# A change to a kernel

A Trainium2 kernel in raw Bass. Each change is traced through the code before it is run; then its result is given, and at the end why.

## The inputs

From the reference program:

~~~python
D_MODEL = 1024
BATCH = 1
SEQ = 512
DEPTH = 1
D_MIX = D_MODEL
A_HEADS = 8
A_HEAD_DIM = 64
A_WIDTH = A_HEADS * A_HEAD_DIM
IDX_HEADS = 8
IDX_DIM = 32
TOPK_MAX = 256
B_HEADS = 8
B_NOPE_DIM = 64
B_ROPE_DIM = 32
B_V_DIM = 64
B_WIDTH = B_HEADS * B_V_DIM
Q_LORA = 256
KV_LORA = 128
ROPE_THETA = 10000.0
Q_BLOCK = 128
DEEPNORM_ALPHA = (2 * DEPTH) ** 0.25
DEEPNORM_BETA = (8 * DEPTH) ** -0.25
LN_EPS = 1e-5
RMS_EPS = 1e-6
IN_SPLITS = (A_WIDTH, A_WIDTH, A_WIDTH, A_WIDTH, IDX_HEADS * IDX_DIM, IDX_DIM, IDX_HEADS,
             Q_LORA, KV_LORA, B_ROPE_DIM, B_WIDTH)
D_IN = sum(IN_SPLITS)
kernel_name = "hymba_dsa_mla_deepnorm_layer"
_drawn_inputs = setup_inputs
def setup_inputs(seed: int = 0) -> dict:
    key = jax.random.key(seed)
    ks = jax.random.split(key, 10)
    x = jax.random.normal(ks[0], (BATCH, SEQ, D_MODEL), jnp.float32)
    positions = jnp.broadcast_to(jnp.arange(SEQ, dtype=jnp.int32), (BATCH, SEQ))
    col_scale = jnp.concatenate([
        jnp.ones((2 * A_WIDTH,), jnp.float32),
        jnp.full((A_WIDTH,), DEEPNORM_BETA, jnp.float32),
        jnp.ones((D_IN - 3 * A_WIDTH,), jnp.float32)])
    w_in = jax.random.normal(ks[1], (DEPTH, D_MODEL, D_IN), jnp.float32) * (D_MODEL ** -0.5) * col_scale
    q_norm_g = 1.0 + 0.01 * jax.random.normal(ks[2], (DEPTH, Q_LORA), jnp.float32)
    w_uq = jax.random.normal(ks[3], (DEPTH, Q_LORA, B_HEADS * (B_NOPE_DIM + B_ROPE_DIM)), jnp.float32) * (Q_LORA ** -0.5)
    kv_norm_g = 1.0 + 0.01 * jax.random.normal(ks[4], (DEPTH, KV_LORA), jnp.float32)
    ukv_scale = jnp.concatenate([jnp.ones((B_NOPE_DIM,), jnp.float32),
                                 jnp.full((B_V_DIM,), DEEPNORM_BETA, jnp.float32)])
    w_ukv = (jax.random.normal(ks[5], (DEPTH, KV_LORA, B_HEADS, B_NOPE_DIM + B_V_DIM), jnp.float32)
             * (KV_LORA ** -0.5) * ukv_scale).reshape(DEPTH, KV_LORA, B_HEADS * (B_NOPE_DIM + B_V_DIM))
    w_out = jax.random.normal(ks[6], (DEPTH, D_MIX, D_MODEL), jnp.float32) * (D_MIX ** -0.5) * DEEPNORM_BETA
    ln_g = 1.0 + 0.01 * jax.random.normal(ks[7], (DEPTH, D_MODEL), jnp.float32)
    ln_b = 0.01 * jax.random.normal(ks[8], (DEPTH, D_MODEL), jnp.float32)
    return {"x": x, "positions": positions, "w_in": w_in, "q_norm_g": q_norm_g,
            "w_uq": w_uq, "kv_norm_g": kv_norm_g, "w_ukv": w_ukv, "w_out": w_out,
            "ln_g": ln_g, "ln_b": ln_b}
def setup_inputs(seed=0):
    import zlib
    import numpy as np
    out = dict(_drawn_inputs(seed))
    spreads = {}
    factors = {'q_norm_g': 8.0, 'w_uq': 3.33, 'kv_norm_g': 8.0, 'ln_g': 5.73, 'ln_b': 5.982}
    for name, (base, spread) in spreads.items():
        noise = np.random.default_rng([zlib.crc32(name.encode()), seed]).standard_normal(out[name].shape)
        drawn = base * np.exp(spread * noise) if base else spread * noise
        out[name] = __import__('jax').numpy.asarray(drawn.astype(out[name].dtype))
    for name, factor in factors.items():
        out[name] = (out[name] * factor).astype(out[name].dtype)
    return out
~~~

## The kernel

This version passes the check below. Parts that the changes do not touch are left out, as marked.

~~~python
import numpy as np
import concourse.bass as bass
from concourse import mybir
from contextlib import ExitStack
P = 128
SEQ, D_MODEL = 512, 1024
TT = SEQ // P
KT = D_MODEL // P
A_HEADS, A_DIM = 8, 64
A_WIDTH = A_HEADS * A_DIM
IDX_HEADS, IDX_DIM = 8, 32
TOP_K = min(256, SEQ // 4)
B_HEADS, NOPE, ROPE_D, V_DIM = 8, 64, 32, 64
B_QK = NOPE + ROPE_D
Q_LORA, KV_LORA = 256, 128
QL_T = Q_LORA // P
ALPHA = 2 ** 0.25
LN_EPS, RMS_EPS = 1e-5, 1e-6
BANK = 512
FREQ_A, FREQ_B = A_DIM // 2, ROPE_D // 2
NFREQ = FREQ_A + FREQ_B
NEG = -3.0e38
TAKEN = -3.3e38
def build(nc, x, xT, positions, freqs, w_in, q_norm_g, w_uq, kv_norm_g, w_ukv, w_out, ln_g, ln_b, out):
    f32, f32r, i32 = mybir.dt.float32, mybir.dt.float32r, mybir.dt.int32
    ACT, ALU = mybir.ActivationFunctionType, mybir.AluOpType
    c0 = 4 * A_WIDTH
    N_IDX = IDX_HEADS * IDX_DIM + IDX_DIM + IDX_HEADS
    N_LAT = Q_LORA + KV_LORA + ROPE_D
    GROUPS = [(c0, N_IDX), (c0 + N_IDX, N_LAT), (0, BANK), (A_WIDTH, BANK), (2 * A_WIDTH, BANK),
              (3 * A_WIDTH, BANK), (c0 + N_IDX + N_LAT, BANK)]
    G_IDX, G_LAT, G_Q, G_K, G_V, G_GA, G_GB = range(7)
    NG = len(GROUPS)
# ... lines 34 to 37 left out
    LOADS = [(w_in_v[:, 2 * q:2 * q + 2, c:c + n], n) for c, n in GROUPS for q in range(KT // 2)]
    C_UQN = 2 * len(LOADS)
    LOADS.append((w_uq_v[:, :, 0:B_HEADS * NOPE], B_HEADS * NOPE))
    C_UQP = 2 * len(LOADS)
    LOADS.append((w_uq_v[:, :, B_HEADS * NOPE:B_HEADS * B_QK], B_HEADS * ROPE_D))
    C_UKN = 2 * len(LOADS)
    C_UKV = C_UKN + 1
    LOADS.append((w_ukv_v, BANK))
    C_OUT = 2 * len(LOADS)
    LOADS += [(w_out_v[:, k], BANK) for k in range(KT)]
    NCHUNK = 2 * len(LOADS)
    RING = 8
    RPAIR = RING // 2
    def width(c):
        return LOADS[c // 2][1]
    ORDER = [3, 2, 1, 0]
    HEADS = A_HEADS
    NU_A = TT * HEADS
    NU = 2 * NU_A
    NPASS = 2 * TT
    def unit(u):
        v, h = divmod(u, HEADS)
        m = ORDER[v % TT]
        return v, m, h, (m + 1) * P
    O_AFTER = [NU_A + HEADS * (i + 1) + OT_AT - T_LAG for i in range(TT - 1)] + [NU]
    slots = []
    for u in range(NU + 1):
        if u < NU:
            slots.append(u)
        for i in range(TT):
            for b in range(2):
                if u == O_AFTER[i] + b * (i < TT - 1):
                    slots.append((i, b))
    OUT_AT = [NU_A + HEADS * (i + 1) + OT_AT + 2 for i in range(TT)]
    slot_of = {x: n for n, x in enumerate(slots)}
    base = -(-nc.sbuf_base // 64) * 64
    def sb(name, kib, shape, dt=f32):
        return nc.alloc_sbuf_tensor_at(name, shape, dt, offset=base + int(kib * 1024))
    x_hi = sb("x_hi", 0, [P, KT, SEQ], f32r)
    x_lo = sb("x_lo", 16, [P, KT, SEQ], f32r)
    qbT = sb("qbT", 0, [B_QK, B_HEADS, SEQ])
    kaT_swap = sb("kaT_swap", 16, [P, A_HEADS, SEQ], f32r)
    wo_lo_a = sb("wo_lo_a", 16, [P, KT // 2, 2, BANK], f32r)
    w_hi = sb("w_hi", 32, [P, RING, BANK], f32r)
    w_lo = sb("w_lo", 48, [P, RING, BANK], f32r)
    wo_hi = sb("wo_hi", 32, [P, KT, 2, BANK], f32r)
    w_raw = sb("w_raw", 64, [P, RING, BANK])
    qpe_tok = sb("qpe_tok", 76, [P, TT, B_HEADS * ROPE_D])
    x_res = sb("x_res", 64, [P, 2, D_MODEL])
    lng = sb("lng", 72, [P, D_MODEL])
    lnb = sb("lnb", 76, [P, D_MODEL])
    iqT = sb("iqT", 80, [P, IDX_HEADS, SEQ - P], f32r)
    ikT = sb("ikT", 92, [P, SEQ], f32r)
    latT_hi = sb("latT_hi", 80, [P, QL_T + 1, SEQ], f32r)
    latT_lo = sb("latT_lo", 86, [P, QL_T + 1, SEQ], f32r)
    oT0 = sb("oT0", 80, [P, 2, KT, P], f32r)
    o_norm = sb("o_norm", 92, [P, A_WIDTH])
    tmp = sb("tmp", 94, [P, 2, BANK])
    y = sb("y", 94, [P, D_MODEL])
    x_raw = sb("x_raw", 98, [P, KT, SEQ])
    iq_st = sb("iq_st", 98, [P, TT - 1, IDX_HEADS, 4, IDX_DIM])
    ik_st = sb("ik_st", 110, [P, TT, 4, IDX_DIM])
    q_st = sb("q_st", 98, [P, TT, A_HEADS, 2, A_DIM])
    kaT = sb("kaT", 98, [P, A_HEADS, SEQ], f32r)
    wo_lo_b = sb("wo_lo_b", 98, [P, KT // 2, 2, BANK], f32r)
    q_tok = sb("q_tok", 114, [P, TT, A_WIDTH])
    k_tok = sb("k_tok", 122, [P, TT, A_WIDTH])
    kbT = sb("kbT", 114, [B_QK, B_HEADS, SEQ])
    relu = sb("relu", 130, [P, 4, BANK])
    q_tmp = sb("q_tmp", 130, [P, 2, BANK])
    vb = sb("vb", 130, [P, TT, B_HEADS * V_DIM])
    idx_tok = sb("idx_tok", 138, [P, TT, N_IDX])
# ... lines 110 to 115 left out
    k_st = sb("k_st", 178, [P, TT, A_HEADS, 2, A_DIM])
    probs = sb("probs", 178, [P, NPROBS, BANK])
    trig_tmp = sb("trig_tmp", 178, [P, 2, 2 * TT * NFREQ])
    probsT = sb("probsT", 188, [P, 3, BANK])
    causal = sb("causal", 194, [P, SEQ])
    score = sb("score", 196, [P, (2 + 3 + 4) * P])
    trig = sb("trig", 200.5, [P, 2, TT, NFREQ])
    ident = sb("ident", 202, [P, P])
    kpe_tok = sb("kpe_tok", 202.5, [P, TT, ROPE_D])
    small = sb("small", 203, [P, 256])
    pos_i = sb("pos_i", 204, [P, TT], i32)
    freq_sb = sb("freq_sb", 204.25, [P, NFREQ])
    def wo_lo(k, half):
        return (wo_lo_a if k < KT // 2 else wo_lo_b)[:, k % (KT // 2), half]
    SCORE_AT = {1: 0, 2: 2 * P, 3: 5 * P}
    at = 0
    def col(n):
        nonlocal at
        at += n
        return small[:, at - n:at]
    pos_f, iw = col(TT), col(TT * IDX_HEADS)
    ssq, lat_r = col(2 * TT), col(2 * TT)
    gq, gkv = col(QL_T), col(1)
    top8 = col(8 * (TT - 1))
    neg_max, row_sum, rinv = col(8), col(NU), col(HEADS)
    stats, aggr, rstd = col(12), col(3), col(1)
    minus_half = col(2 * TT)
    with ExitStack() as ctx:
        ps = ctx.enter_context(nc.psum_tensor("ps", [P, 8, BANK], f32))
        acc, side = ps[:, 0:4], ps[:, 4:8]
        ps_o, ps_y, ps_s, ps_pT = ps[:, 0:2], ps[:, 2:4], ps[:, 4:6], ps[:, 6:8]
        def sem(name):
            return ctx.enter_context(nc.semaphore(name))
        x_loaded = [sem(f"x_loaded{i}") for i in range(5)]
        w_loaded = [sem(f"w_loaded{i}") for i in range(RPAIR)]
        pos_loaded, norm_g_loaded, ln_loaded = sem("pos_loaded"), sem("norm_g_loaded"), sem("ln_loaded")
        xres_loaded = [sem(f"xres_loaded{i}") for i in range(2)]
        kaT_swapped, kpe_copied, stored = sem("kaT_swapped"), sem("kpe_copied"), sem("stored")
        const_ready = sem("const_ready")
        x_hi_ready, x_lo_ready = sem("x_hi_ready"), sem("x_lo_ready")
# ... lines 156 to 173 left out
        scores_ready, masked_ready, probs_ready = sem("scores_ready"), sem("masked_ready"), sem("probs_ready")
        transposed, probsT_copied = sem("transposed"), sem("probsT_copied")
        pv_done = sem("pv_done")
        o_ps_read, o_ready = sem("o_ps_read"), sem("o_ready")
        oT_hi_ready, oT_lo_ready = sem("oT_hi_ready"), sem("oT_lo_ready")
        out_ps_ready, out_ps_read, y_ready = sem("out_ps_ready"), sem("out_ps_read"), sem("y_ready")
# ... lines 180 to 182 left out
        F_IQ, F_IK = 0, 2 * (TT - 1)
        F_LOGIT = F_IK + 1
        F_LAT = F_LOGIT + (TT - 1) * IDX_HEADS
        F_QT = F_LAT + QL_T + 1
        F_KT = F_QT + A_HEADS
        F_END = F_KT + A_HEADS
        A_QPE = NG * TT
        A_QN = A_QPE + TT
        A_KN = A_QN + 4
        A_VB = A_KN + 4
        A_END = A_VB + TT
        A_QPET, A_KPET = A_END + 2, A_END + 6
        def seen(n):
            return 2 * (n // 4)
        def last_seen(fills, bank):
            return seen([n for n in fills if n % 4 == bank][-1]) + 2
        ACC_LAST = [last_seen([*range(A_END), A_QPET, A_QPET + 1, A_KPET], b) for b in range(4)]
        SIDE_LAST = [last_seen(range(F_END), b) for b in range(4)]
        def wait_chunk_used(eng, c):
            g, k = divmod(c, KT)
            if k < KT - 1:
                eng.wait_ge(chunk_used, (KT - 1) * g + k + 1)
            else:
                eng.wait_ge(acc_ready, TT * (g + 1))
        def wait_tok(eng, g, m):
            eng.wait_ge(acc_read[m], 2 * (g + 1))
        def wait_wo_hi(eng, j):
            if j < RING:
                eng.wait_ge(wo_hi_ready, j + 1)
            else:
                eng.wait_ge(w_hi_ready, C_OUT + j - RING + 1)
        @block.sync
        def _(sp):
            def load(q):
                if q >= RPAIR and 2 * q < C_OUT + RING:
                    sp.wait_ge(w_lo_ready, 2 * (q - RPAIR) + 2)
                elif q >= RPAIR:
                    sp.wait_ge(w_lo_ready, C_OUT + q - RPAIR - C_OUT // 2 + 1)
                    sp.wait_ge(wo_lo_ready, q - RPAIR - C_OUT // 2 + 1)
                src, n = LOADS[q]
                s = 2 * (q % RPAIR)
                sp.dma_start(w_raw[:, s:s + 2, 0:n], src).then_inc(w_loaded[q % RPAIR], 16)
            xT_v = xT.rearrange("(k p) t -> p k t", p=P)
            for q, (a, b) in enumerate(((0, 1), (1, 2), (2, 4), (4, 6), (6, 8))):
                sp.dma_start(x_raw[:, a:b, :], xT_v[:, a:b, :]).then_inc(x_loaded[q], 16)
                if q >= 2:
                    load(q - 1)
                if q == 2:
                    sp.dma_start(pos_i[:, :], positions).then_inc(pos_loaded, 16)
                    sp.dma_start(freq_sb[:, :], freqs).then_inc(pos_loaded, 16)
            sp.dma_start(gq, q_norm_g).then_inc(norm_g_loaded, 16)
            sp.dma_start(gkv, kv_norm_g).then_inc(norm_g_loaded, 16)
            for q in range(RPAIR, C_OUT // 2):
                load(q)
            sp.wait_ge(acc_ready, NG * TT)
            for b in range(4):
                sp.wait_ge(side_read[b], SIDE_LAST[b])
            for a in range(2):
                sp.dma_start(kaT_swap[A_DIM * a:A_DIM * (a + 1)].bitcast(f32), kaT[A_DIM * (1 - a):A_DIM * (2 - a)].bitcast(f32)).then_inc(kaT_swapped, 16)
            sp.wait_ge(acc_ready, A_END + 2)
            for q in range(C_OUT // 2, C_OUT // 2 + RPAIR):
                load(q)
            sp.wait_ge(acc_read[2], ACC_LAST[2])
            sp.dma_start(kbT[NOPE:B_QK, 1:B_HEADS, :],
                         kbT[NOPE:B_QK, 0:1, :].broadcast_to([ROPE_D, B_HEADS - 1, SEQ])).then_inc(kpe_copied, 16)
            for q in range(C_OUT // 2 + RPAIR, len(LOADS)):
                load(q)
            sp.wait_ge(w_lo_ready, C_OUT + KT)
            sp.wait_ge(wo_lo_ready, KT)
            sp.dma_start(lng[:, :], ln_g.broadcast_to([P, D_MODEL])).then_inc(ln_loaded, 16)
            sp.dma_start(lnb[:, :], ln_b.broadcast_to([P, D_MODEL])).then_inc(ln_loaded, 16)
            for i in range(2):
                m = ORDER[i]
                sp.dma_start(x_res[:, i, :], x[m * P:(m + 1) * P, :]).then_inc(xres_loaded[i], 16)
            for i, m in enumerate(ORDER):
                for b in range(2):
                    cols = slice(BANK * b, BANK * (b + 1))
                    sp.wait_ge(y_ready, 2 * i + b + 1)
                    sp.dma_start(out[m * P:(m + 1) * P, cols], y[:, cols]).then_inc(stored, 16)
                if i + 2 < TT:
                    m2 = ORDER[i + 2]
                    sp.dma_start(x_res[:, i, :], x[m2 * P:(m2 + 1) * P, :]).then_inc(xres_loaded[i], 16)
            sp.wait_ge(stored, 32 * TT)
        @block.gpsimd
        def _(pool):
            pool.memset(warm[:, :], 0.0).then_inc(warm_ready, 1)
            pool.memset(causal[:, :], 0.0).then_inc(const_ready, 1)
            pool.memset(ident[:, :], 0.0).then_inc(const_ready, 1)
            pool.memset(minus_half, -0.5).then_inc(const_ready, 1)
            pool.wait_ge(const_ready, 3)
            pool.affine_select(out=causal[:, :], in_=causal[:, :], compare_op=ALU.is_ge, fill=NEG,
                               base=SEQ - P, pattern=[[-1, SEQ]], channel_multiplier=1).then_inc(const_ready, 1)
            pool.affine_select(out=ident[:, :], in_=ident[:, :], compare_op=ALU.not_equal, fill=1.0,
                               base=0, pattern=[[-1, P]], channel_multiplier=1).then_inc(const_ready, 1)
            def rotate_queries(m):
                wait_tok(pool, G_Q, m)
                if m == 0:
                    pool.wait_ge(trig_ready, 1)
                    pool.wait_ge(relu_used, (TT - 1) * IDX_HEADS)
                src, t1, t2 = (v.rearrange("p (h a f) -> p h a f", a=2, f=FREQ_A)
                               for v in (q_tok[:, m, :], q_tmp[:, 0, :], q_tmp[:, 1, :]))
                cos, sin = (trig[:, j, m, 0:FREQ_A].unsqueeze(1).broadcast_to([P, A_HEADS, FREQ_A]) for j in (1, 0))
                if m > 0:
                    pool.wait_ge(q_rotated, 2 * m)
                for a in range(2):
                    pool.tensor_tensor(t1[:, :, a], src[:, :, a], cos, ALU.mult).then_inc(q_step, 1)
                    pool.tensor_tensor(t2[:, :, a], src[:, :, 1 - a], sin, ALU.mult).then_inc(q_step, 1)
                pool.wait_ge(q_step, 4 * (m + 1))
                pool.tensor_tensor(src[:, :, 0], t1[:, :, 0], t2[:, :, 0], ALU.subtract).then_inc(q_rotated, 1)
                pool.tensor_tensor(src[:, :, 1], t1[:, :, 1], t2[:, :, 1], ALU.add).then_inc(q_rotated, 1)
            for c in range(C_OUT):
                n, s = width(c), c % RING
                pool.wait_ge(w_loaded[(c // 2) % RPAIR], 16 * (c // 2 // RPAIR + 1))
                pool.wait_ge(w_hi_ready, c + 1)
                pool.tensor_tensor(w_lo[:, s, 0:n], w_raw[:, s, 0:n], w_hi[:, s, 0:n], ALU.subtract).then_inc(w_lo_ready, 1)
                if c == KT * (G_Q + 1) - 1:
                    pool.wait_ge(const_ready, 5)
                    pool.wait_ge(lat_ms_ready, 1)
                    pool.tensor_tensor(lat_r, lat_r, minus_half, ALU.pow).then_inc(lat_rs_ready, 1)
                if c in Q_ROTATE_AT:
                    rotate_queries(Q_ROTATE_AT.index(c))
            for k in range(KT):
                c = C_OUT + 2 * k
                pool.wait_ge(w_loaded[(c // 2) % RPAIR], 16 * (c // 2 // RPAIR + 1))
                wait_wo_hi(pool, c - C_OUT)
                if k == 0:
                    pool.wait_ge(scores_ready, NU_A)
                pool.tensor_tensor(wo_lo(k, 0), w_raw[:, c % RING, :], wo_hi[:, k, 0], ALU.subtract).then_inc(w_lo_ready, 1)
            for i in range(TT):
                pool.wait_ge(var_ready, i + 1)
                pool.tensor_tensor(rstd, aggr[:, 2:3], minus_half[:, 0:1], ALU.pow).then_inc(rstd_ready, 1)
        @block.scalar
        def _(act):
            act.dma_start(w_raw[:, 0:2, 0:N_IDX], LOADS[0][0]).then_inc(w_loaded[0], 16)
            def split_hi(c):
                n, s = width(c), c % RING
                act.wait_ge(w_loaded[(c // 2) % RPAIR], 16 * (c // 2 // RPAIR + 1))
                if c >= C_OUT:
                    k, half = divmod(c - C_OUT, 2)
                    dst = wo_hi[:, k, half]
                else:
                    dst = w_hi[:, s, 0:n]
                    if c >= RING:
                        wait_chunk_used(act, c - RING)
                act.activation(dst, w_raw[:, s, 0:n], ACT.Copy).then_inc(w_hi_ready, 1)
            def evac_group(g):
                dst = {G_IDX: idx_tok, G_LAT: lat_tok, G_Q: q_tok, G_K: k_tok, G_V: va}.get(g, gate)
                off = A_WIDTH if g == G_GB else 0
                n = GROUPS[g][1]
                if g == G_GA:
                    act.wait_ge(relu_used, (TT - 1) * IDX_HEADS)
                    act.wait_ge(kpe_rotated, TT)
                    act.wait_ge(side_ready, F_LAT + QL_T + 1)
                for m in range(TT):
                    act.wait_ge(acc_ready, TT * g + m + 1)
                    act.activation(dst[:, m, off:off + n], acc[:, m, 0:n],
                                   ACT.Silu if g in (G_GA, G_GB) else ACT.Copy).then_inc(acc_read[m], 2)
            for k in range(KT):
                act.wait_ge(x_loaded[k if k < 2 else 1 + k // 2], 16)
                act.activation(x_hi[:, k, :], x_raw[:, k, :], ACT.Copy).then_inc(x_hi_ready, 1)
                split_hi(k)
            def evac_idxT(n):
                act.wait_ge(side_ready, n + 1)
                if n < F_IK:
                    m, quad = divmod(n, 2)
                    dst = iqT[:, 4 * quad:4 * quad + 4, m * P:(m + 1) * P]
                else:
                    dst = ikT[:, :].rearrange("p (a b) -> p a b", a=4)
                act.activation(dst, side[:, n % 4].rearrange("p (a b) -> p a b", a=4), ACT.Copy).then_inc(side_read[n % 4], 2)
            def relu_unit(i):
                n, N = F_LOGIT + i, (2 + i // IDX_HEADS) * P
                act.wait_ge(side_ready, n + 1)
                if i >= 4:
                    act.wait_ge(relu_used, i - 3)
                act.activation(relu[:, i % 4, 0:N], side[:, n % 4, 0:N], ACT.Relu, scale=IDX_DIM ** -0.5).then_inc(side_read[n % 4], 2)
            def evac_lat_hi():
                act.wait_ge(norm_g_loaded, 32)
                for t in range(QL_T + 1):
                    n = F_LAT + t
                    act.wait_ge(side_ready, n + 1)
                    act.activation(latT_hi[:, t, :], side[:, n % 4], ACT.Copy,
                                   scale=gq[:, t:t + 1] if t < QL_T else gkv).then_inc(lat_hi_ready, 1)
            def evac_qT(h):
                n = F_QT + h
                act.wait_ge(side_ready, n + 1)
                act.activation(qaT[:, h, :], side[:, n % 4], ACT.Copy).then_inc(side_read[n % 4], 2)
# ... lines 369 to 404 left out
            for first, dst in ((A_QN, qbT), (A_KN, kbT)):
                for p in range(4):
                    act.wait_ge(acc_ready, first + p + 1)
                    act.activation(dst[0:NOPE, 2 * p, :], acc[0:NOPE, p], ACT.Copy).then_inc(acc_read[p], 1)
            def evac_qpeT(j):
                quad, r = divmod(j, 2)
                act.wait_ge(acc_ready, A_END + quad + 1)
                ins = act.activation(qbT[NOPE:B_QK, 4 * quad + r, :], ps_y[32 * r:32 * r + 32, quad], ACT.Copy)
                if r == 1:
                    ins.then_inc(acc_read[2 + quad], 1)
            def exp_unit(u):
                N = unit(u)[3]
                act.wait_ge(masked_ready, u + 1)
                act.activation(probs[:, u % NPROBS, 0:N], probs[:, u % NPROBS, 0:N], ACT.Exp, bias=neg_max[:, u % 8:u % 8 + 1],
                               scale=-1.0, accum_out=row_sum[:, u:u + 1]).then_inc(probs_ready, 1)
# ... lines 420 to 424 left out
            def copy_probsT(u):
                N = unit(u)[3]
                act.wait_ge(transposed, slot_of[u] + 1)
                if u >= 3:
                    act.wait_ge(pv_done, u - 2)
                act.activation(probsT[:, u % 3, 0:N], ps_pT[:, slot_of[u] % 2, 0:N], ACT.Copy).then_inc(probsT_copied, 1)
            def copy_oT_hi(i, b):
                n = slot_of[i, b]
                if i >= 2 and b == 0:
                    act.wait_ge(out_ps_ready, 2 * (i - 1))
                act.wait_ge(transposed, n + 1)
                act.activation((oT0, oT1)[i % 2][:, 0, 4 * b:4 * b + 4, :],
                               ps_pT[:, n % 2].rearrange("p (a b) -> p a b", a=4), ACT.Copy).then_inc(oT_hi_ready, 1)
            for u in range(NU + T_LAG):
# ... lines 439 to 447 left out
                if u == PET_AT + 7:
                    act.wait_ge(acc_ready, A_END + 3)
                    act.activation(kbT[NOPE:B_QK, 0, :], ps_y[0:ROPE_D, 0], ACT.Copy).then_inc(acc_read[2], 2)
                if 0 <= u - WO_LATE < RING:
                    split_hi(C_OUT + RING + u - WO_LATE)
# ... lines 453 to 455 left out
        def _(dve):
            count = [0]
            def step(ins):
                ins.then_inc(dve_step, 1)
                count[0] += 1
                return count[0]
            def after(ins):
                dve.wait_ge(dve_step, step(ins))
            V = nc.vector
            def x_low(k):
                dve.wait_ge(x_loaded[k if k < 2 else 1 + k // 2], 16)
                dve.wait_ge(x_hi_ready, k + 1)
                V.tensor_tensor(x_lo[:, k, :], x_raw[:, k, :], x_hi[:, k, :], ALU.subtract).then_inc(x_lo_ready, 1)
# ... lines 469 to 472 left out
            ROUND = 1.5 * 2 ** 23
# ... lines 474 to 479 left out
            for half in range(2):
                dst = ang[:, half * nt:(half + 1) * nt].rearrange("p (t f) -> p t f", t=TT)
                last = step(V.tensor_tensor(dst, pos_f.unsqueeze(2).broadcast_to([P, TT, NFREQ]),
                                            freq_sb[:, :].unsqueeze(1).broadcast_to([P, TT, NFREQ]), ALU.mult))
            dve.wait_ge(dve_step, last)
            for half in range(2):
                s = slice(half * nt, (half + 1) * nt)
                last = step(V.tensor_scalar(turns[:, s], ang[:, s], float(1 / two_pi), 0.25 * half, ALU.mult, ALU.add))
            x_low(4)
            dve.wait_ge(dve_step, last)
            after(V.tensor_scalar(turns, turns, ROUND, ROUND, ALU.add, ALU.subtract))
            x_low(5)
# ... lines 492 to 496 left out
            V.tensor_scalar(ang, ang, 3.1415925, -3.1415925, ALU.min, ALU.max).then_inc(trig_arg_ready, 1)
            def rope(dst, src, m, heads, half, f0, wait=None):
                n = heads * 2 * half
                s4 = src.rearrange("p (h a f) -> p h a f", a=2, f=half)
# ... lines 501 to 505 left out
                for a in range(2):
                    step(V.tensor_tensor(t1[:, :, a], s4[:, :, a], cos, ALU.mult))
                    last = step(V.tensor_tensor(t2[:, :, a], s4[:, :, 1 - a], sin, ALU.mult))
                dve.wait_ge(dve_step, last)
                step(V.tensor_tensor(d4[:, :, 0], t1[:, :, 0], t2[:, :, 0], ALU.subtract))
                after(V.tensor_tensor(d4[:, :, 1], t1[:, :, 1], t2[:, :, 1], ALU.add))
# ... lines 512 to 519 left out
            for m in range(TT):
# ... lines 521 to 529 left out
                last = step(V.tensor_copy(kst[:, 0:2].bitcast(f32r), k3))
                dve.wait_ge(dve_step, last)
                if m > 0:
                    for a in (1, 3):
# ... lines 534 to 536 left out
            for m in range(TT):
                wait_tok(dve, G_LAT, m)
                for j, (a, b) in enumerate(((0, Q_LORA), (Q_LORA, Q_LORA + KV_LORA))):
                    src = lat_tok[:, m, a:b]
                    last = step(V.tensor_tensor_reduce(out=tmp[:, m % 2, a:b], in0=src, in1=src, scale=1.0, scalar=0.0,
                                                       op0=ALU.mult, op1=ALU.add, accum_out=ssq[:, 2 * m + j:2 * m + j + 1]))
                dve.wait_ge(dve_step, last)
            ssq2, lat_r2 = (v.rearrange("p (t j) -> p t j", j=2) for v in (ssq, lat_r))
            for j, n in enumerate((Q_LORA, KV_LORA)):
                last = step(V.tensor_scalar(lat_r2[:, :, j], ssq2[:, :, j], 1.0 / n, RMS_EPS, ALU.mult, ALU.add))
            dve.wait_ge(dve_step, last)
            dve.sem_inc(lat_ms_ready, 1)
            dve.wait_ge(lat_rs_ready, 1)
# ... lines 550 to 557 left out
            for i in range((TT - 1) * IDX_HEADS):
                m, h = 1 + i // IDX_HEADS, i % IDX_HEADS
                N = (m + 1) * P
# ... lines 561 to 580 left out
            for t in range(QL_T + 1):
                n = F_LAT + t
                dve.wait_ge(lat_hi_ready, t + 1)
                V.scalar_tensor_tensor(out=latT_lo[:, t, :], in0=side[:, n % 4], scalar=gq[:, t:t + 1] if t < QL_T else gkv,
                                       in1=latT_hi[:, t, :], op0=ALU.mult, op1=ALU.subtract).then_inc(side_read[n % 4], 2)
            def split_parts(dst, src, done):
                d, v = dst, src.rearrange("p (h d) -> p h d", d=A_DIM)
                after(V.tensor_copy(d[:, :, 0].bitcast(f32r), v))
                V.tensor_tensor(d[:, :, 1].bitcast(f32r), v, d[:, :, 0], ALU.subtract).then_inc(done, 1)
# ... lines 590 to 601 left out
            for first, dst in ((A_QN, qbT), (A_KN, kbT)):
                for p in range(4):
                    dve.wait_ge(acc_ready, first + p + 1)
                    V.tensor_copy(dst[0:NOPE, 2 * p + 1, :], acc[NOPE:P, p]).then_inc(acc_read[p], 1)
            def evac_qpeT(j):
                quad, r = divmod(j, 2)
                dve.wait_ge(acc_ready, A_END + quad + 1)
                ins = V.tensor_copy(qbT[NOPE:B_QK, 4 * quad + 2 + r, :], ps_y[64 + 32 * r:96 + 32 * r, quad])
                if r == 1:
                    ins.then_inc(acc_read[2 + quad], 1)
            def mask_unit(u):
# ... lines 613 to 621 left out
                V.tensor_tensor_reduce(out=probs[:, u % NPROBS, 0:N], in0=ps_s[:, u % 2, 0:N], in1=bias, scale=-scale,
                                       scalar=3.0e38, op0=ALU.add, op1=ALU.min,
                                       accum_out=neg_max[:, u % 8:u % 8 + 1]).then_inc(masked_ready, 1)
            def normalise(v):
                dve.wait_ge(pv_done, HEADS * (v + 1))
                after(V.reciprocal(rinv, row_sum[:, HEADS * v:HEADS * (v + 1)]))
                V.tensor_tensor(o_norm[:, :].rearrange("p (h d) -> p h d", h=HEADS),
                                ps_o[:, v % 2].rearrange("p (h d) -> p h d", h=HEADS),
                                rinv.unsqueeze(2).broadcast_to([P, HEADS, A_DIM]), ALU.mult).then_inc(o_ps_read, 1)
            def apply_gate(v):
                m = ORDER[v % TT]
                cols = slice(A_WIDTH * (v // TT), A_WIDTH * (v // TT + 1))
                dve.wait_ge(o_ps_read, v + 1)
                wait_tok(dve, G_GB if v >= TT else G_GA, m)
                V.tensor_tensor(gate[:, m, cols], o_norm[:, :], gate[:, m, cols], ALU.mult).then_inc(o_ready, 1)
            def copy_oT_lo(i, b):
                dst = (oT0, oT1)[i % 2]
                dve.wait_ge(oT_hi_ready, 2 * i + b + 1)
                V.tensor_tensor(dst[:, 1, 4 * b:4 * b + 4, :], ps_pT[:, slot_of[i, b] % 2].rearrange("p (a b) -> p a b", a=4),
                                dst[:, 0, 4 * b:4 * b + 4, :], ALU.subtract).then_inc(oT_lo_ready, 1)
            def wo_high(j):
                c = C_OUT + j
                dve.wait_ge(w_loaded[(c // 2) % RPAIR], 16 * (c // 2 // RPAIR + 1))
                if j == 0:
                    dve.wait_ge(acc_ready, A_END)
                V.tensor_copy(wo_hi[:, j // 2, j % 2], w_raw[:, c % RING, :]).then_inc(wo_hi_ready, 1)
            def wo_low(k):
                c = C_OUT + 2 * k + 1
                dve.wait_ge(w_loaded[(c // 2) % RPAIR], 16 * (c // 2 // RPAIR + 1))
                wait_wo_hi(dve, c - C_OUT)
                if k == 0:
                    dve.wait_ge(scores_ready, NU_A)
                V.tensor_tensor(wo_lo(k, 1), w_raw[:, c % RING, :], wo_hi[:, k, 1], ALU.subtract).then_inc(wo_lo_ready, 1)
            def ln_residual(i, b):
                src = ps_s if i == TT - 1 else ps_y
                cols = slice(BANK * b, BANK * (b + 1))
                if b == 0:
                    dve.wait_ge(xres_loaded[i % 2], 16 * (i // 2 + 1))
                    if i > 0:
                        dve.wait_ge(stored, 32 * i)
                dve.wait_ge(out_ps_ready, 2 * i + b + 1)
                V.scalar_tensor_tensor(out=y[:, cols], in0=x_res[:, i % 2, cols], scalar=ALPHA, in1=src[:, b],
                                       op0=ALU.mult, op1=ALU.add).then_inc(out_ps_read, 1)
                dve.wait_ge(out_ps_read, 2 * i + b + 1)
                step(V.bn_stats(stats[:, 6 * b:6 * b + 6], y[:, cols]))
            def ln_stats(i):
                dve.wait_ge(dve_step, count[0])
                after(V.bn_aggr(aggr[:, 0:2], stats))
                V.tensor_scalar(aggr[:, 2:3], aggr[:, 1:2], LN_EPS, None, ALU.add).then_inc(var_ready, 1)
            def ln_centre(i, b):
                cols = slice(BANK * b, BANK * (b + 1))
                if i == 0 and b == 0:
                    dve.wait_ge(ln_loaded, 32)
                step(V.scalar_tensor_tensor(out=y[:, cols], in0=y[:, cols], scalar=aggr[:, 0:1], in1=lng[:, cols],
                                            op0=ALU.subtract, op1=ALU.mult))
            def ln_scale(i, b):
                cols = slice(BANK * b, BANK * (b + 1))
                dve.wait_ge(dve_step, count[0])
                dve.wait_ge(rstd_ready, i + 1)
                V.scalar_tensor_tensor(out=y[:, cols], in0=y[:, cols], scalar=rstd, in1=lnb[:, cols],
                                       op0=ALU.mult, op1=ALU.add).then_inc(y_ready, 1)
            def ln_schedule(t):
                u = OUT_AT[t]
                return [(u + 5, lambda: ln_residual(t, 0)), (u + 8, lambda: ln_residual(t, 1)), (u + 9, lambda: ln_stats(t)),
                        (u + 9, lambda: ln_centre(t, 0)), (u + 10, lambda: ln_centre(t, 1)),
                        (u + 10, lambda: ln_scale(t, 0)), (u + 11, lambda: ln_scale(t, 1))]
            for u in range(NU):
                mask_unit(u)
                v, j = divmod(u, HEADS)
                i = v - TT
                if v > 0 and j == PV_LAG:
                    normalise(v - 1)
                if v > 0 and j == (PV_LAG + 1 if v <= TT else PV_LAG):
                    apply_gate(v - 1)
                if 0 < u <= TT:
# ... lines 697 to 701 left out
                if 0 <= u - WO_EARLY < RING:
                    wo_high(u - WO_EARLY)
                if 0 <= u - NU_A < 4:
                    wo_low(u - NU_A)
                if 0 <= u - WO_LATE - 3 < RING and (u - WO_LATE - 3) % 2 == 0:
                    wo_low(4 + (u - WO_LATE - 3) // 2)
                if 0 < i and OT_AT <= j < OT_AT + 2:
                    copy_oT_lo(i - 1, j - OT_AT)
                for t in range(TT - 2):
                    for at_u, take in ln_schedule(t):
                        if at_u == u:
                            take()
            normalise(NPASS - 1)
            apply_gate(NPASS - 1)
            for b in range(2):
                copy_oT_lo(TT - 1, b)
            for t in range(TT):
                for at_u, take in ln_schedule(t):
                    if at_u >= NU or t >= TT - 2:
                        take()
        @block.tensor
        def _(pe):
            mm = nc.tensor.matmul
            def products(dst, pairs, start, stop):
                for j, (a, b) in enumerate(pairs):
                    ins = mm(dst, a, b, start=start and j == 0, stop=stop and j == len(pairs) - 1)
                return ins
            def group(g, beside=None):
                n = GROUPS[g][1]
                for k in range(KT):
                    c = KT * g + k
                    s = c % RING
# ... lines 734 to 761 left out
            def fill(n):
                if n >= 4:
                    pe.wait_ge(side_read[n % 4], seen(n))
                return side[:, n % 4]
# ... lines 766 to 778 left out
            def idx_logits(i):
                m, h = 1 + i // IDX_HEADS, i % IDX_HEADS
                N = (m + 1) * P
                bank = fill(F_LOGIT + i)
                if i == 0:
                    for n in range(F_IK - 3, F_IK + 1):
                        pe.wait_ge(side_read[n % 4], seen(n) + 2)
                mm(bank[:, 0:N], iqT[:, h, (m - 1) * P:m * P], ikT[:, 0:N], start=True, stop=True).then_inc(side_ready, 1)
            def lat_transposes():
                pe.wait_ge(lat_normed, 2 * TT)
                for t in range(QL_T + 1):
                    bank = fill(F_LAT + t)
                    for m in range(TT):
                        ins = nc.tensor.transpose(bank[:, m * P:(m + 1) * P], lat_tok[:, m, t * P:(t + 1) * P], ident[:, :])
                    ins.then_inc(side_ready, 1)
            def a_transposes(first, src, h):
                bank = fill(first + h)
                for m in range(TT):
                    if h == 0:
                        pe.wait_ge(q_split if first == F_QT else k_split, m + 1)
                    ins = nc.tensor.transpose(bank[:, m * P:(m + 1) * P], src[:, m, h].rearrange("p a d -> p (a d)"), ident[:, :])
                ins.then_inc(side_ready, 1)
# ... lines 801 to 824 left out
            def wait_chunk(c):
                pe.wait_ge(w_hi_ready, c + 1)
                pe.wait_ge(w_lo_ready, c + 1)
# ... lines 828 to 847 left out
            for p in range(4):
                pe.wait_ge(acc_read[p], seen(A_KN + p))
                s, cols = C_UKN % RING, slice(p * P, (p + 1) * P)
                products(acc[:, p], ((w_hi[:, s, cols], latT_hi[:, QL_T, :]), (w_hi[:, s, cols], latT_lo[:, QL_T, :]),
                                     (w_lo[:, s, cols], latT_hi[:, QL_T, :])), True, True).then_inc(acc_ready, 1)
            def qpe_transposes():
                pe.wait_ge(qpe_rotated, TT)
                for quad in range(2):
                    pe.wait_ge(acc_read[2 + quad], seen(A_QPET + quad))
                    for m in range(TT):
                        ins = nc.tensor.transpose(ps_y[:, quad, m * P:(m + 1) * P], qpe_tok[:, m, quad * P:(quad + 1) * P], ident[:, :])
                    ins.then_inc(acc_ready, 1)
            def kpe_transposes():
                pe.wait_ge(kpe_rotated, TT)
                pe.wait_ge(acc_read[2], seen(A_KPET))
                for m in range(TT):
                    ins = nc.tensor.transpose(ps_y[0:ROPE_D, 0, m * P:(m + 1) * P], kpe_tok[:, m, :], ident[:, :])
                ins.then_inc(acc_ready, 1)
            def scores(u):
# ... lines 867 to 870 left out
                else:
                    pe.wait_ge(masked_ready, u - 1)
                t = slice(m * P, (m + 1) * P)
                if v < TT:
# ... lines 875 to 895 left out
            def slot(n):
                if n < 2:
                    pe.wait_ge(side_read[2 + n], SIDE_LAST[2 + n])
                elif isinstance(slots[n - 2], int):
                    pe.wait_ge(probsT_copied, slots[n - 2] + 1)
                else:
                    i, b = slots[n - 2]
                    pe.wait_ge(oT_lo_ready, 2 * i + b + 1)
                return ps_pT[:, n % 2]
            def transposes(u):
                v, m, h, N = unit(u)
                bank = slot(slot_of[u])
                pe.wait_ge(probs_ready, u + 1)
                for j in range(m + 1):
                    ins = nc.tensor.transpose(bank[:, j * P:(j + 1) * P], probs[:, u % NPROBS, j * P:(j + 1) * P], ident[:, :])
                ins.then_inc(transposed, 1)
            def outputs(u):
                v, m, h, N = unit(u)
                if h == 0:
                    if v < 2:
                        pe.wait_ge(acc_read[v], ACC_LAST[v])
                    else:
                        pe.wait_ge(o_ps_read, v - 1)
                    if v == 0:
                        for t in range(TT):
# ... lines 921 to 923 left out
                for j in range(m + 1):
                    ins = mm(ps_o[:, v % 2, h * A_DIM:(h + 1) * A_DIM], probsT[:, u % 3, j * P:(j + 1) * P],
                             vals[:, j, h * A_DIM:(h + 1) * A_DIM], start=(j == 0), stop=(j == m))
                ins.then_inc(pv_done, 1)
            def o_transposes(i, b):
                m = ORDER[i]
                bank = slot(slot_of[i, b])
                pe.wait_ge(o_ready, TT + i + 1)
                for j in range(4):
                    ins = nc.tensor.transpose(bank[:, j * P:(j + 1) * P], gate[:, m, (4 * b + j) * P:(4 * b + j + 1) * P], ident[:, :])
                ins.then_inc(transposed, 1)
            def out_products(i, a, z):
                last = i == TT - 1
                for n in range(a, z):
                    b, r = divmod(n, 3 * KT)
                    k, j = divmod(r, 3)
                    if b == 0 and j == 0 and k in (0, KT // 2):
                        pe.wait_ge(oT_hi_ready, 2 * i + 1 + (k > 0))
                        pe.wait_ge(oT_lo_ready, 2 * i + 1 + (k > 0))
                    if n == 0:
                        if i == 0:
                            pe.wait_ge(w_lo_ready, C_OUT + KT)
                            pe.wait_ge(wo_lo_ready, KT)
                    if r == 0:
                        if last:
                            pe.wait_ge(masked_ready, NU)
                        elif i == 0:
                            pe.wait_ge(acc_read[2 + b], ACC_LAST[2 + b])
                        else:
                            pe.wait_ge(out_ps_read, 2 * i - 1 + b)
                    o, w = ((0, wo_hi[:, k, b]), (0, wo_lo(k, b)), (1, wo_hi[:, k, b]))[j]
                    ins = mm((ps_s if last else ps_y)[:, b], oT[i % 2][:, o, k, :], w, start=(r == 0), stop=(r == 3 * KT - 1))
                    if r == 3 * KT - 1:
                        ins.then_inc(out_ps_ready, 1)
            oT = (oT0, oT1)
            NSTEP = 6 * KT
            per = NSTEP // HEADS
            for u in range(NU + PV_LAG):
                if 2 <= u < NU:
                    scores(u)
                if 0 <= u - T_LAG < NU:
                    transposes(u - T_LAG)
                if u - PV_LAG >= 0:
                    outputs(u - PV_LAG)
# ... lines 968 to 970 left out
                    kpe_transposes()
                i, j = divmod(u - NU_A, HEADS)
                if 0 < i < TT and OT_AT <= j < OT_AT + 2:
                    o_transposes(i - 1, j - OT_AT)
                for t in range(TT - 1):
                    if 0 <= u - OUT_AT[t] < HEADS:
                        out_products(t, per * (u - OUT_AT[t]), per * (u - OUT_AT[t] + 1))
            done = per * (NU + PV_LAG - OUT_AT[TT - 2])
            out_products(TT - 2, done, NSTEP - LAST_STEPS)
            for b in range(2):
                o_transposes(TT - 1, b)
            out_products(TT - 2, NSTEP - LAST_STEPS, NSTEP)
            out_products(TT - 1, 0, NSTEP)
LAST_STEPS = 6
NWARM = 12
T_LAG, PV_LAG = 3, 4
NPROBS = 5
OT_AT = 5
QT_AT, KT_AT = 4, 4
PET_AT = 8
WO_EARLY, WO_LATE = 14, 36
Q_ROTATE_AT = [28, 33, 38, 43]
def kernel(**inputs):
    import concourse.bacc as bacc
    from concourse.bass_utils import run_bass_kernel_spmd
# ... lines 996 to 999 left out
    def parts(w, n):
        return np.concatenate([w[:, :, :n].reshape(w.shape[0], -1), w[:, :, n:].reshape(w.shape[0], -1)], axis=1)
    freqs = np.concatenate([np.float32(10000.0) ** (-np.arange(0, d, 2, dtype=np.float32) / np.float32(d))
                            for d in (A_DIM, ROPE_D)]).astype(np.float32)
    arrays = {
# ... lines 1005 to 1007 left out
        "freqs": np.tile(freqs, (P, 1)),
# ... lines 1009 to 1018 left out
    aps = {n: nc.dram_tensor(f"in_{n}", v.shape, mybir.dt.from_np(v.dtype), kind="ExternalInput").ap()
           for n, v in arrays.items()}
    out = nc.dram_tensor("out_y", (SEQ, D_MODEL), mybir.dt.float32, kind="ExternalOutput").ap()
# ... lines 1022 to 1025 left out
~~~

## The check

Each version is built for the chip and then run in the instruction-level simulator with its race detector on. The run must end, and the outputs must be finite and agree with the reference within bounds. A version can fail by a data race, a semaphore race, a deadlock, NaN or inf, wrong values, a read of memory that it has not written, or a refusal by the build. The simulator fills memory that was never written with NaN and refuses most reads of bytes that still belong to an earlier tile. The race detector takes semaphore waits and drains, with what follows from them, as order. Queue order serves between TensorE's matmuls and transposes, except in the row-tile case below; on another engine it does not order a compute instruction's write after an earlier compute instruction's read, whatever the distance. It also counts as data races, when nothing orders them, two engines on one PSUM bank and 32-partition quadrant, reads included; two matmuls from different row tiles of one tiling mode into one bank and quadrant; and two Pool instructions in which different Q7 cores both read or both write the same 16 partitions, the cores being counted from each operand's start partition. A wait on an engine's compute instruction covers its earlier compute instructions. Most reads of SBUF or PSUM bytes last written under another tensor's name are refused, padding included.

## Change 1, to the kernel above

~~~diff
--- before.py
+++ after.py
@@ -69,6 +69,8 @@
                 if u == O_AFTER[i] + b * (i < TT - 1):
                     slots.append((i, b))
     OUT_AT = [NU_A + HEADS * (i + 1) + OT_AT + 2 for i in range(TT)]
+    PIECES = [[slice(0, BANK), slice(BANK, D_MODEL)]] * (TT - 1) + [[slice(0, BANK), slice(BANK, BANK + BANK // 2),
+                                                                    slice(BANK + BANK // 2, D_MODEL)]]
     slot_of = {x: n for n, x in enumerate(slots)}
     base = -(-nc.sbuf_base // 64) * 64
     def sb(name, kib, shape, dt=f32):
@@ -94,6 +96,7 @@
     o_norm = sb("o_norm", 92, [P, A_WIDTH])
     tmp = sb("tmp", 94, [P, 2, BANK])
     y = sb("y", 94, [P, D_MODEL])
+    y_last = sb("y_last", 0, [P, D_MODEL])
     x_raw = sb("x_raw", 98, [P, KT, SEQ])
     iq_st = sb("iq_st", 98, [P, TT - 1, IDX_HEADS, 4, IDX_DIM])
     ik_st = sb("ik_st", 110, [P, TT, 4, IDX_DIM])
@@ -127,6 +130,8 @@
     freq_sb = sb("freq_sb", 204.25, [P, NFREQ])
     def wo_lo(k, half):
         return (wo_lo_a if k < KT // 2 else wo_lo_b)[:, k % (KT // 2), half]
+    def y_of(i):
+        return y_last if i == TT - 1 else y
     SCORE_AT = {1: 0, 2: 2 * P, 3: 5 * P}
     at = 0
     def col(n):
@@ -138,7 +143,7 @@
     gq, gkv = col(QL_T), col(1)
     top8 = col(8 * (TT - 1))
     neg_max, row_sum, rinv = col(8), col(NU), col(HEADS)
-    stats, aggr, rstd = col(12), col(3), col(1)
+    stats, aggr, rstd = col(24), col(3), col(1)
     minus_half = col(2 * TT)
     with ExitStack() as ctx:
         ps = ctx.enter_context(nc.psum_tensor("ps", [P, 8, BANK], f32))
@@ -206,6 +211,9 @@
                 eng.wait_ge(acc_ready, TT * (g + 1))
         def wait_tok(eng, g, m):
             eng.wait_ge(acc_read[m], 2 * (g + 1))
+        def out_ps(i, b):
+            bank = (ps_s[:, 0], ps_s[:, 1], ps_o[:, 0])[b] if i == TT - 1 else ps_y[:, b]
+            return bank[:, 0:PIECES[i][b].stop - PIECES[i][b].start]
         def wait_wo_hi(eng, j):
             if j < RING:
                 eng.wait_ge(wo_hi_ready, j + 1)
@@ -255,14 +263,13 @@
                 m = ORDER[i]
                 sp.dma_start(x_res[:, i, :], x[m * P:(m + 1) * P, :]).then_inc(xres_loaded[i], 16)
             for i, m in enumerate(ORDER):
-                for b in range(2):
-                    cols = slice(BANK * b, BANK * (b + 1))
+                for b, cols in enumerate(PIECES[i]):
                     sp.wait_ge(y_ready, 2 * i + b + 1)
-                    sp.dma_start(out[m * P:(m + 1) * P, cols], y[:, cols]).then_inc(stored, 16)
+                    sp.dma_start(out[m * P:(m + 1) * P, cols], y_of(i)[:, cols]).then_inc(stored, 16)
                 if i + 2 < TT:
                     m2 = ORDER[i + 2]
                     sp.dma_start(x_res[:, i, :], x[m2 * P:(m2 + 1) * P, :]).then_inc(xres_loaded[i], 16)
-            sp.wait_ge(stored, 32 * TT)
+            sp.wait_ge(stored, 16 * sum(len(pieces) for pieces in PIECES))
         @block.gpsimd
         def _(pool):
             pool.memset(warm[:, :], 0.0).then_inc(warm_ready, 1)
@@ -653,32 +660,34 @@
                     dve.wait_ge(scores_ready, NU_A)
                 V.tensor_tensor(wo_lo(k, 1), w_raw[:, c % RING, :], wo_hi[:, k, 1], ALU.subtract).then_inc(wo_lo_ready, 1)
             def ln_residual(i, b):
-                src = ps_s if i == TT - 1 else ps_y
-                cols = slice(BANK * b, BANK * (b + 1))
+                cols, v = PIECES[i][b], y_of(i)
+                src = out_ps(i, b)
                 if b == 0:
                     dve.wait_ge(xres_loaded[i % 2], 16 * (i // 2 + 1))
-                    if i > 0:
+                    if 0 < i < TT - 1:
                         dve.wait_ge(stored, 32 * i)
                 dve.wait_ge(out_ps_ready, 2 * i + b + 1)
-                V.scalar_tensor_tensor(out=y[:, cols], in0=x_res[:, i % 2, cols], scalar=ALPHA, in1=src[:, b],
+                V.scalar_tensor_tensor(out=v[:, cols], in0=x_res[:, i % 2, cols], scalar=ALPHA, in1=src,
                                        op0=ALU.mult, op1=ALU.add).then_inc(out_ps_read, 1)
                 dve.wait_ge(out_ps_read, 2 * i + b + 1)
-                step(V.bn_stats(stats[:, 6 * b:6 * b + 6], y[:, cols]))
+                n = BANK if i < TT - 1 else BANK // 2
+                for a in range(cols.start // n, cols.stop // n):
+                    step(V.bn_stats(stats[:, 6 * a:6 * a + 6], v[:, a * n:(a + 1) * n]))
             def ln_stats(i):
                 dve.wait_ge(dve_step, count[0])
-                after(V.bn_aggr(aggr[:, 0:2], stats))
+                after(V.bn_aggr(aggr[:, 0:2], stats[:, 0:12 if i < TT - 1 else 24]))
                 V.tensor_scalar(aggr[:, 2:3], aggr[:, 1:2], LN_EPS, None, ALU.add).then_inc(var_ready, 1)
             def ln_centre(i, b):
-                cols = slice(BANK * b, BANK * (b + 1))
+                cols, v = PIECES[i][b], y_of(i)
                 if i == 0 and b == 0:
                     dve.wait_ge(ln_loaded, 32)
-                step(V.scalar_tensor_tensor(out=y[:, cols], in0=y[:, cols], scalar=aggr[:, 0:1], in1=lng[:, cols],
+                step(V.scalar_tensor_tensor(out=v[:, cols], in0=v[:, cols], scalar=aggr[:, 0:1], in1=lng[:, cols],
                                             op0=ALU.subtract, op1=ALU.mult))
             def ln_scale(i, b):
-                cols = slice(BANK * b, BANK * (b + 1))
+                cols, v = PIECES[i][b], y_of(i)
                 dve.wait_ge(dve_step, count[0])
                 dve.wait_ge(rstd_ready, i + 1)
-                V.scalar_tensor_tensor(out=y[:, cols], in0=y[:, cols], scalar=rstd, in1=lnb[:, cols],
+                V.scalar_tensor_tensor(out=v[:, cols], in0=v[:, cols], scalar=rstd, in1=lnb[:, cols],
                                        op0=ALU.mult, op1=ALU.add).then_inc(y_ready, 1)
             def ln_schedule(t):
                 u = OUT_AT[t]
@@ -711,14 +720,22 @@
                     for at_u, take in ln_schedule(t):
                         if at_u == u:
                             take()
+            for at_u, take in ln_schedule(TT - 3):
+                if at_u >= NU:
+                    take()
             normalise(NPASS - 1)
             apply_gate(NPASS - 1)
             for b in range(2):
                 copy_oT_lo(TT - 1, b)
-            for t in range(TT):
-                for at_u, take in ln_schedule(t):
-                    if at_u >= NU or t >= TT - 2:
-                        take()
+            for t in range(TT - 2, TT):
+                pieces = range(len(PIECES[t]))
+                for b in pieces:
+                    ln_residual(t, b)
+                ln_stats(t)
+                for b in pieces:
+                    ln_centre(t, b)
+                for b in pieces:
+                    ln_scale(t, b)
         @block.tensor
         def _(pe):
             mm = nc.tensor.matmul
@@ -937,6 +954,8 @@
                 for n in range(a, z):
                     b, r = divmod(n, 3 * KT)
                     k, j = divmod(r, 3)
+                    cols = PIECES[i][b]
+                    half, wcols = cols.start // BANK, slice(cols.start % BANK, cols.start % BANK + cols.stop - cols.start)
                     if b == 0 and j == 0 and k in (0, KT // 2):
                         pe.wait_ge(oT_hi_ready, 2 * i + 1 + (k > 0))
                         pe.wait_ge(oT_lo_ready, 2 * i + 1 + (k > 0))
@@ -946,13 +965,16 @@
                             pe.wait_ge(wo_lo_ready, KT)
                     if r == 0:
                         if last:
-                            pe.wait_ge(masked_ready, NU)
+                            if b < 2:
+                                pe.wait_ge(masked_ready, NU)
+                            else:
+                                pe.wait_ge(o_ps_read, NPASS - 1)
                         elif i == 0:
                             pe.wait_ge(acc_read[2 + b], ACC_LAST[2 + b])
                         else:
                             pe.wait_ge(out_ps_read, 2 * i - 1 + b)
-                    o, w = ((0, wo_hi[:, k, b]), (0, wo_lo(k, b)), (1, wo_hi[:, k, b]))[j]
-                    ins = mm((ps_s if last else ps_y)[:, b], oT[i % 2][:, o, k, :], w, start=(r == 0), stop=(r == 3 * KT - 1))
+                    o, w = ((0, wo_hi[:, k, half]), (0, wo_lo(k, half)), (1, wo_hi[:, k, half]))[j]
+                    ins = mm(out_ps(i, b), oT[i % 2][:, o, k, :], w[:, wcols], start=(r == 0), stop=(r == 3 * KT - 1))
                     if r == 3 * KT - 1:
                         ins.then_inc(out_ps_ready, 1)
             oT = (oT0, oT1)
@@ -980,7 +1002,7 @@
             for b in range(2):
                 o_transposes(TT - 1, b)
             out_products(TT - 2, NSTEP - LAST_STEPS, NSTEP)
-            out_products(TT - 1, 0, NSTEP)
+            out_products(TT - 1, 0, 3 * KT * len(PIECES[TT - 1]))
 LAST_STEPS = 6
 NWARM = 12
 T_LAG, PV_LAG = 3, 4
~~~

### Trace

1. Hunks in order.
- `PIECES`: two 512-column slices for i = 0..2; for i = 3, the slices 0:512, 512:768 and 768:1024.
- `y_last`: 4 KiB at offset 0, same place as `qbT` and `x_hi`.
- `y_of`: selects `y_last` for i = 3.
- `stats`: 12 to 24 columns of `small`.
- `out_ps`: PSUM source per piece; i = 3 uses `ps_s` 0, `ps_s` 1 and `ps_o` 0.
- sync: stores per piece; the final `stored` total changes.
- `ln_residual`, `ln_stats`, `ln_centre`, `ln_scale`: per piece; the `stored` wait is dropped for i = 3; statistics in 256-column groups.
- DVE tail: the leftover of t = 1 moves before `normalise(NPASS - 1)`; explicit loops follow for t = 2, 3.
- `out_products`: `half`, `wcols`, new bank wait; the last call runs 72 steps.
The bodies of `scores`, `mask_unit` and `outputs` are partly left out and are not guessed at.

2. Does `small` still hold all columns? The sum is 4 + 32 + 8 + 8 + 2 + 1 + 24 + 8 + 64 + 8 + 24 + 3 + 1 + 8 = 195, below 256. `small` occupies 203 to 204 KiB, so `pos_i` is not touched.

3. What lives under `y_last`? `qbT` is 8 × 512 × 4 = 16 KiB from 0, so bytes 0..4095 are its heads 0 and 1, plus the old `x_hi` on partitions 96..127. `kaT_swap` begins at 16 KiB. The readers of those bytes late in the run are the PE's B scores, issued for u < 64. The first write is `ln_residual(3, 0)`, after `dve.wait_ge(out_ps_ready, 7)`. That increment rides on a matmul issued after every score, and a wait on an engine's compute instruction covers its earlier compute instructions. The ACT writes of `qbT` precede the scores that consume them; the exact wait is in omitted lines of `scores`, but the next writer sits far behind both. No DMA touches 0..4 KiB before the final stores. The WAR question is closed by the `out_ps_ready` wait.

4. Is `y_last` read before it is written under that name? Each piece is written whole by the residual, then `dve.wait_ge(out_ps_read, 2 * i + b + 1)` precedes its `bn_stats`. Centre and scale use the same slices, and the stores too. Three slices cover 0..1023. No unwritten read.

5. Semaphore counts. i = 0, 1, 2 give 2 each, and i = 3 gives 3, for `out_ps_ready`, `out_ps_read` and `y_ready`: values 7, 8, 9. Waits for i = 3 are 2·3 + b + 1 = 7, 8, 9. Stores number 9, so the final wait is 144 = 16 × 9. The PE waits on `out_ps_read` only for i = 1, 2: values 3, 4. ACT's `out_ps_ready` wait in `copy_oT_hi` uses 2 and 4, which do not move. Each of these counters has one compute engine incrementing it. `stored` is waited at 32 and 64 by the DVE: stores of i = 2 need `y_ready` 5, which comes after the wait for 64, so no other increments can meet it.

6. The dropped `stored >= 96` wait: what else did it order? `y` of i = 2 is not rewritten, since i = 3 goes to `y_last`. `aggr[:, 0:1]` is read by `ln_centre(2, ·)` and overwritten by `bn_aggr` of i = 3. Between them stands the DVE wait `out_ps_read >= 7`, whose incrementing instruction is after `ln_scale(2, 1)` on the same engine, so those reads are covered. `rstd` is rewritten by Pool after `var_ready >= 4`, incremented by a DVE instruction later than `ln_scale(2, 1)`. Pool's read of `aggr[:, 2:3]` for i = 2 is ended by `rstd_ready >= 3`. `stats` of i = 2 was read by `bn_aggr` inside `after(...)`, which waits before anything overwrites it. Each reuse has a wait.

7. Statistics groups. i < 3: n = 512, piece 0 gives a = 0 and piece 1 gives a = 1, hence stats 0:6 and 6:12; the aggregate reads 0:12. i = 3: n = 256, piece 0 gives a = 0, 1, piece 1 gives a = 2, piece 2 gives a = 3, hence 0:24. `stats[:, 0:12 if i < TT - 1 else 24]` parses with the conditional as the stop. Equal groups aggregate to the same mean and variance. `dve.wait_ge(dve_step, count[0])` counts all four, as each goes through `step`.

8. Banks for i = 3. Piece 0 fills bank 4 (512 columns), piece 1 fills columns 0:256 of bank 5; both wait `masked_ready >= 64`, after the last DVE reads of the score banks. Piece 2 fills columns 0:256 of bank 0. Who last used bank 0? Passes alternate `v % 2`, so v = 6 wrote it and `normalise(6)` read it as the seventh `o_ps_read` increment. `pe.wait_ge(o_ps_read, NPASS - 1)` is 7, exact. `normalise(7)` reads bank 1 and does not collide. While DVE reads piece 0 in bank 4, PE writes bank 5 and then bank 0, never the same. The first matmul of each piece has `start=(r == 0)`, which clears only that bank's bits; the Trainium skill's PSUM page gives the zero region as the whole 2 KiB bank of the written quadrants, and no other open group shares bank 0, 4 or 5.

9. Weight columns. For 0:512: `half` 0, `wcols` 0:512. For 512:1024 (i < 3): `half` 1, 0:512. For 512:768: `half` 1, 0:256. For 768:1024: `half` 1, 256:512. Outputs are 512, 512, 256, 256 wide, all matching. n runs 0..71 for i = 3, n = 48 starts b = 2 with r = 0, n = 71 has r = 23 and increments. For i = 2, 48 steps remain two pieces. Operands stay f32r moving and f32 PSUM, at most one bank.

10. Tail order: can the moved leftovers deadlock? `OUT_AT` is 47, 55, 63, 71. For t = 0 the entries are 52..58, all inside the loop. For t = 1 they are 60, 63, 64, 64, 65, 65, 66: both residuals run inside, and five entries are taken by the new loop. Those need `rstd_ready >= 2`, produced by Pool after `var_ready >= 2`; Pool's earlier work needs `w_loaded` and `wo_hi`, fed by DVE steps through u = 46. Then `normalise(7)` waits `pv_done` 64. PE reaches outputs at u = 67 while doing `out_products(2, 0..30)`, which needs `out_ps_read` 3 and 4 from u = 60 and 63. PE then does steps 30..42 and waits `o_ready` 8, given by `apply_gate(7)`, which does not wait for the end of product 2. `ln_residual(2, 0)` waits `stored >= 64`; `y_ready` 3 and 4 have been issued by `ln_scale(1, ·)`. No cycle.

11. Order inside the explicit loops: all residuals, stats, all centres, all scales. `ln_scale` waits the current `dve_step` count, covering all in-place centre writes. `ln_loaded` is waited in t = 0 only, earlier on the same engine. `x_res` slot 1 for i = 3 is loaded after `y_ready` 4 and waited with `xres_loaded[1] >= 32`. DVE operands: one PSUM input at most, all starting at partition 0, so they are legal.

12. Weighing. No printed line yields a fault. The riskiest new accesses are the write of `y_last` over `qbT`, closed by `dve.wait_ge(out_ps_ready, 2 * i + b + 1)`, and the reuse of bank 0, closed by `pe.wait_ge(o_ps_read, NPASS - 1)`. The forecast is that the version passes, with a small remainder for omitted lines.

Verdict before the run: it passes the check (chance of passing: 92 in 100).

### Result

The version passed the check.

## Why change 1 passed

A near version failed with a data race:

~~~text
PsumBankConflict: PSUM bank conflict (core 0): DVE READ(ps) and the earlier PE WRITE(ps) both use PSUM bank 5, partitions 0-31, and nothing orders them: the earlier instruction is PE instruction #1555 and engine DVE is only synchronized with PE instructions through #1536.
Prior Instruction I-4370 :  PE Matmult out=[dt.float32@ps_set+2816:[[4096, 128], [1, 256]]] in=[dt.float32r@wo_hi_56_set+6912:[[8192, 128], [1, 256]], dt.float32r@oT1_89_set+768:[[2048, 128], [1, 128]]] start_tensor_calc=False stop_tensor_calc=False tile_size=(128, 128) tile_position=(0, 0) 
[cut]
~~~

From that version to this one:

~~~diff
--- before.py
+++ after.py
@@ -212,4 +212,7 @@
         def wait_tok(eng, g, m):
             eng.wait_ge(acc_read[m], 2 * (g + 1))
+        def out_ps(i, b):
+            bank = (ps_s[:, 0], ps_s[:, 1], ps_o[:, 0])[b] if i == TT - 1 else ps_y[:, b]
+            return bank[:, 0:PIECES[i][b].stop - PIECES[i][b].start]
         def wait_wo_hi(eng, j):
             if j < RING:
@@ -659,5 +662,5 @@
             def ln_residual(i, b):
                 cols, v = PIECES[i][b], y_of(i)
-                src = (ps_s if i == TT - 1 else ps_y)[:, :, :].rearrange("p a b -> p (a b)")
+                src = out_ps(i, b)
                 if b == 0:
                     dve.wait_ge(xres_loaded[i % 2], 16 * (i // 2 + 1))
@@ -665,5 +668,5 @@
                         dve.wait_ge(stored, 32 * i)
                 dve.wait_ge(out_ps_ready, 2 * i + b + 1)
-                V.scalar_tensor_tensor(out=v[:, cols], in0=x_res[:, i % 2, cols], scalar=ALPHA, in1=src[:, cols],
+                V.scalar_tensor_tensor(out=v[:, cols], in0=x_res[:, i % 2, cols], scalar=ALPHA, in1=src,
                                        op0=ALU.mult, op1=ALU.add).then_inc(out_ps_read, 1)
                 dve.wait_ge(out_ps_read, 2 * i + b + 1)
@@ -949,5 +952,4 @@
             def out_products(i, a, z):
                 last = i == TT - 1
-                dst = (ps_s if last else ps_y)[:, :, :].rearrange("p a b -> p (a b)")
                 for n in range(a, z):
                     b, r = divmod(n, 3 * KT)
@@ -964,5 +966,8 @@
                     if r == 0:
                         if last:
-                            pe.wait_ge(masked_ready, NU)
+                            if b < 2:
+                                pe.wait_ge(masked_ready, NU)
+                            else:
+                                pe.wait_ge(o_ps_read, NPASS - 1)
                         elif i == 0:
                             pe.wait_ge(acc_read[2 + b], ACC_LAST[2 + b])
@@ -970,5 +975,5 @@
                             pe.wait_ge(out_ps_read, 2 * i - 1 + b)
                     o, w = ((0, wo_hi[:, k, half]), (0, wo_lo(k, half)), (1, wo_hi[:, k, half]))[j]
-                    ins = mm(dst[:, cols], oT[i % 2][:, o, k, :], w[:, wcols], start=(r == 0), stop=(r == 3 * KT - 1))
+                    ins = mm(out_ps(i, b), oT[i % 2][:, o, k, :], w[:, wcols], start=(r == 0), stop=(r == 3 * KT - 1))
                     if r == 3 * KT - 1:
                         ins.then_inc(out_ps_ready, 1)
~~~

The easiest place to break is the split of the last block's second half. `PIECES` cuts it into 512:768 and 768:1024, and DVE may read piece 1 while PE computes piece 2.

In the near version both quarters were slices of the flattened `ps_s`, so both lay in bank 5. After `dve.wait_ge(out_ps_ready, 2 * i + b + 1)` at 8, DVE was free to read piece 1, yet PE was already writing piece 2.

The message fits. Output offset 2816 is 5 × 512 + 256, the upper half of bank 5. `wo_hi` offset 6912 is k = 6, half 1, column 256. That makes it the 19th matmul of piece 2, and #1555 is 19 past the synchronized #1536. The DVE read is likely `ln_residual(3, 1)`.

Disjoint columns do not help. By the check's stated rule and the Trainium skill's PSUM page, two engines may not be in one bank and quadrant at the same time.

Now `(ps_s[:, 0], ps_s[:, 1], ps_o[:, 0])[b]` puts piece 2 in bank 0. Bank 0's last reader is `normalise(6)`, the seventh `o_ps_read` increment, and `pe.wait_ge(o_ps_read, NPASS - 1)` waits for 7. `normalise(7)` reads bank 1.

On a chip. No chip run of this version is shown, and a pass in the simulator leaves that open.

The trace in hindsight. The forecast was right. Step 8 decided it, by placing the three pieces in banks 4, 5 and 0 and closing bank 0's reuse with the wait for 7. It spelled out only DVE's read of piece 0. The pair that failed nearby, the read of piece 1 beside the writes of piece 2, follows from its banks but was not stated.

Step 5 is false in "only for i = 1, 2: values 3, 4": `2 * i - 1 + b` gives 1, 2, 3 and 4. Step 10 is false in "through u = 46": the last `wo_low` there is at u = 45. Neither changes the outcome.

Step 3 left the score side's wait on the `qbT` writes to omitted lines of `scores`. The pass settles that doubt, and the bank 0 reuse, for the simulator only.

To carry over. When a PSUM output is split into smaller pieces so that one engine can read a piece while TensorE writes the next, check that the pieces lie in different banks, and that a newly borrowed bank waits for its last reader.
